# A change to a kernel

A Trainium2 kernel in Tile. Each change is traced through the code before it is run; then its result is given, and at the end why.

## The inputs

From the reference program:

~~~python
D_MODEL = 1024
BATCH = 1
SEQ = 2048
DEPTH = 1
D_MIX = D_MODEL
D_A = D_MIX // 2
D_B = D_MIX - D_A
CHUNK = 128
H_A = 4
HD_A = D_A // H_A
H_B = 4
HD_B = D_B // H_B
CONV_W = 31
D_FF = 4 * D_MODEL
IN_COLS = 2 * D_A + 2 * D_B
EPS = 1e-6
kernel_name = "hybrid_sgu_conformer_conv_block"
_drawn_inputs = setup_inputs
def setup_inputs(seed: int = 0) -> dict:
    key = jax.random.key(seed)
    ks = jax.random.split(key, 20)
    f32 = jnp.float32
    nrm = lambda k, shape, scale: jax.random.normal(k, shape, f32) * scale
    return {
        "x": jax.random.normal(ks[0], (BATCH, SEQ, D_MODEL), f32),
        "norm1_g": 1.0 + nrm(ks[1], (DEPTH, D_MODEL), 0.05),
        "w_in": nrm(ks[2], (DEPTH, D_MODEL, IN_COLS), D_MODEL ** -0.5),
        "sgu_ln_g": 1.0 + nrm(ks[3], (DEPTH, D_A), 0.05),
        "sgu_ln_b": nrm(ks[4], (DEPTH, D_A), 0.02),
        "sgu_w": nrm(ks[5], (DEPTH, H_A, CHUNK, CHUNK), CHUNK ** -0.5),
        "sgu_b": 1.0 + nrm(ks[6], (DEPTH, H_A, CHUNK), 0.1),
        "conv_w": nrm(ks[7], (DEPTH, CONV_W, D_B), CONV_W ** -0.5),
        "conv_b": nrm(ks[8], (DEPTH, D_B), 0.02),
        "conv_ln_g": 1.0 + nrm(ks[9], (DEPTH, D_B), 0.05),
        "conv_ln_b": nrm(ks[10], (DEPTH, D_B), 0.02),
        "w_out": nrm(ks[11], (DEPTH, D_MIX, D_MODEL), D_MIX ** -0.5),
        "norm2_g": 1.0 + nrm(ks[12], (DEPTH, D_MODEL), 0.05),
        "w_ff1": nrm(ks[13], (DEPTH, D_MODEL, D_FF), D_MODEL ** -0.5),
        "w_ff2": nrm(ks[14], (DEPTH, D_FF, D_MODEL), D_FF ** -0.5),
        "final_g": 1.0 + nrm(ks[15], (D_MODEL,), 0.05),
    }
def setup_inputs(seed=0):
    import zlib
    import numpy as np
    out = dict(_drawn_inputs(seed))
    spreads = {}
    factors = {'sgu_ln_g': 4.247,
     'sgu_ln_b': 24.792,
     'conv_b': 4.045,
     'conv_ln_b': 7.055,
     'conv_ln_g': 3.636,
     'sgu_b': 2.922}
    for name, (base, spread) in spreads.items():
        noise = np.random.default_rng([zlib.crc32(name.encode()), seed]).standard_normal(out[name].shape)
        drawn = base * np.exp(spread * noise) if base else spread * noise
        out[name] = __import__('jax').numpy.asarray(drawn.astype(out[name].dtype))
    for name, factor in factors.items():
        out[name] = (out[name] * factor).astype(out[name].dtype)
    return out
~~~

## The kernel

This version passes the check below.

~~~python
from contextlib import ExitStack
import concourse.bass as bass
import concourse.tile as tile
from concourse import mybir
from concourse.masks import make_identity
from concourse._compat import with_exitstack
F32 = mybir.dt.float32
F32R = mybir.dt.float32r
BF16 = mybir.dt.bfloat16
AF = mybir.ActivationFunctionType
ALU = mybir.AluOpType
P = 128
D = 1024
S = 2048
NB = 4
TB = 512
KD = D // P
NF = 32
TAPS = 31
HALO = TAPS - 1
EPS = 1e-6
V_G1, V_G2, V_LNG, V_LNB, V_CB, V_CG, V_CBE = 0, 8, 16, 20, 24, 28, 32
V_CW = 36
NV = V_CW + 4 * TAPS
@with_exitstack
def hybrid_block_kernel(
    ctx: ExitStack,
    tc: tile.TileContext,
    x: bass.AP,
    xt: bass.AP,
    w_ct: bass.AP,
    w_v: bass.AP,
    w_o: bass.AP,
    w_1: bass.AP,
    w_2: bass.AP,
    sgu_wt: bass.AP,
    sgu_b: bass.AP,
    vecs: bass.AP,
    final_g: bass.AP,
    out: bass.AP,
):
    nc = tc.nc
    const = ctx.enter_context(tc.tile_pool(name="const", bufs=1))
    main = ctx.enter_context(tc.tile_pool(name="main", bufs=31))
    t2 = ctx.enter_context(tc.tile_pool(name="t2", bufs=12))
    resid = ctx.enter_context(tc.tile_pool(name="resid", bufs=8))
    gpool = ctx.enter_context(tc.tile_pool(name="gpool", bufs=6))
    small = ctx.enter_context(tc.tile_pool(name="small", bufs=4))
    ps_mm = ctx.enter_context(tc.tile_pool(name="ps_mm", bufs=4, space=bass.MemoryType.PSUM))
    ps_cv = ctx.enter_context(tc.tile_pool(name="ps_cv", bufs=2, space=bass.MemoryType.PSUM))
    ps_tp = ctx.enter_context(tc.tile_pool(name="ps_tp", bufs=2, space=bass.MemoryType.PSUM))
    def big(name, dtype=F32):
        return main.tile([P, 1024], dtype, tag="big", name=name)
    def tmp(name, dtype=F32):
        return t2.tile([P, 512], dtype, tag="tmp", name=name)
    def mm_tile(name):
        return ps_mm.tile([P, 512], F32, tag="mm", name=name)
    def tp_tile(name):
        return ps_tp.tile([P, 512], F32, tag="tp", name=name)
    def split(src, hi, lo):
        nc.scalar.copy(hi, src)
        nc.gpsimd.tensor_tensor(lo, src, hi.bitcast(F32), op=ALU.subtract)
    def load_split(ap, name):
        raw = big(f"{name}_raw")
        nc.sync.dma_start(raw, ap)
        hi = big(f"{name}_hi", F32R)
        lo = big(f"{name}_lo", F32R)
        split(raw, hi, lo)
        return hi, lo
    def mm3(ps, terms):
        n = len(terms)
        for i, ((lh, ll), (rh, rl)) in enumerate(terms):
            nc.tensor.matmul(ps, lh, rh, start=(i == 0), stop=False)
            nc.tensor.matmul(ps, lh, rl, start=False, stop=False)
            nc.tensor.matmul(ps, ll, rh, start=False, stop=(i == n - 1))
    def pair(hl, sl):
        return hl[0][:, sl], hl[1][:, sl]
    ident = const.tile([P, P], F32, name="ident")
    make_identity(nc, ident)
    ones = const.tile([P, P], F32, name="ones")
    nc.vector.memset(ones, 1.0)
    nhalf = const.tile([P, 4], F32, name="nhalf")
    nc.vector.memset(nhalf, -0.5)
    vec = const.tile([P, NV], F32, name="vec")
    nc.sync.dma_start(vec, vecs)
    def v(off, j):
        return vec[:, off + j:off + j + 1]
    r1 = const.tile([P, 16], F32, name="r1")
    def rsqrt(dst, src, mul):
        ve = small.tile([P, 4], F32, tag="ve", name="ve")
        n = dst.shape[1]
        nc.vector.tensor_scalar(ve[:, :n], src, mul, EPS, op0=ALU.mult, op1=ALU.add)
        nc.gpsimd.tensor_tensor(dst, ve[:, :n], nhalf[:, :n], op=ALU.pow)
    def sumsq(dst, src):
        junk = t2.tile([P, 1024], BF16, tag="tmp", name="junk")
        nc.scalar.activation(junk, src, AF.Square, accum_out=dst)
    def norm1_stats(b):
        ss = small.tile([P, 4], F32, tag="ss", name="ss1")
        for i in range(4):
            xin = big("xin")
            nc.sync.dma_start(xin, x[(4 * b + i) * P:(4 * b + i + 1) * P, :])
            sumsq(ss[:, i:i + 1], xin)
        rsqrt(r1[:, 4 * b:4 * b + 4], ss, 1.0 / D)
    def make_h(b):
        ps = tp_tile("rbc")
        for i in range(4):
            dg = small.tile([P, P], F32, tag="dg", name="dg")
            nc.vector.tensor_scalar_mul(dg, ident, r1[:, 4 * b + i:4 * b + i + 1])
            nc.tensor.matmul(ps[:, i * P:(i + 1) * P], ones, dg, start=True, stop=True)
        h = []
        for kp in range(4):
            xk = big("xt")
            nc.sync.dma_start(xk, xt[b, kp].rearrange("p a t -> p (a t)"))
            hi, lo = big("h_hi", F32R), big("h_lo", F32R)
            for a in range(2):
                sl = slice(a * 512, a * 512 + 512)
                hf = tmp("hf")
                nc.vector.scalar_tensor_tensor(
                    hf, xk[:, sl], v(V_G1, 2 * kp + a), ps, op0=ALU.mult, op1=ALU.mult)
                split(hf, hi[:, sl], lo[:, sl])
                h.append((hi[:, sl], lo[:, sl]))
        return h
    def proj_cols(h, col, name):
        w = load_split(w_ct[col].rearrange("p k c -> p (k c)"), f"w{col}")
        ps = mm_tile(name)
        mm3(ps, [(pair(w, slice(k * P, k * P + P)), h[k]) for k in range(KD)])
        return ps
    prev_g = [None] * 4
    def stage_g(b, h, mix):
        for j in range(4):
            pg = proj_cols(h, 12 + j, "pg")
            sg = tmp("sg")
            nc.scalar.activation(sg, pg, AF.Sigmoid)
            pv = proj_cols(h, 8 + j, "pv")
            g = gpool.tile([P, HALO + TB], F32, tag="g", name="g")
            if b == 0:
                nc.gpsimd.memset(g[:, :HALO], 0.0)
            else:
                nc.gpsimd.tensor_copy(g[:, :HALO], prev_g[j][:, TB:])
            nc.vector.tensor_tensor(g[:, HALO:], pv, sg, op=ALU.mult)
            prev_g[j] = g
            conv(b, j, g, mix)
    def conv(b, j, g, mix):
        acc = ps_cv.tile([P, 512], F32, tag="cv", name="acc")
        c = tmp("c")
        cw = V_CW + j * TAPS
        nc.vector.tensor_scalar(
            acc, g[:, 0:TB], vec[:, cw:cw + 1], v(V_CB, j), op0=ALU.mult, op1=ALU.add)
        for k in range(1, TAPS):
            nc.vector.scalar_tensor_tensor(
                c if k == TAPS - 1 else acc, g[:, k:k + TB], vec[:, cw + k:cw + k + 1], acc,
                op0=ALU.mult, op1=ALU.add)
        pt = tp_tile("ct")
        st = small.tile([P, 4, 6], F32, tag="st", name="st")
        mv = small.tile([P, 4, 2], F32, tag="mv", name="mv")
        rs = small.tile([P, 4], F32, tag="rs", name="rs")
        ch = tmp("ch")
        for i in range(4):
            nc.tensor.transpose(pt[:, i * P:(i + 1) * P], c[:, i * P:(i + 1) * P], ident)
        for i in range(4):
            nc.vector.bn_stats(st[:, i, :], pt[:, i * P:(i + 1) * P])
            nc.vector.bn_aggr(mv[:, i, :], st[:, i, :])
        rsqrt(rs, mv[:, :, 1], 1.0)
        for i in range(4):
            nc.vector.tensor_scalar(
                ch[:, i * P:(i + 1) * P], pt[:, i * P:(i + 1) * P], mv[:, i, 0:1], rs[:, i:i + 1],
                op0=ALU.subtract, op1=ALU.mult)
        pb = tp_tile("cb")
        for i in range(4):
            nc.tensor.transpose(pb[:, i * P:(i + 1) * P], ch[:, i * P:(i + 1) * P], ident)
        y = tmp("y")
        nc.scalar.activation(y, pb, AF.Silu, scale=v(V_CG, j), bias=v(V_CBE, j))
        split(y, *mix[4 + j])
    def stage_v(b, h, mix):
        wv = []
        for kp in range(4):
            w = load_split(w_v[kp].rearrange("p a c -> p (a c)"), "wv")
            wv += [pair(w, slice(0, 512)), pair(w, slice(512, 1024))]
        vh = []
        for i in range(4):
            ps = mm_tile("pvv")
            mm3(ps, [((h[k][0][:, i * P:(i + 1) * P], h[k][1][:, i * P:(i + 1) * P]), wv[k])
                     for k in range(KD)])
            gv = tmp("gv")
            nc.scalar.activation(gv, ps, AF.Gelu)
            st = small.tile([P, 6], F32, tag="vst", name="vst")
            mv = small.tile([P, 2], F32, tag="vmv", name="vmv")
            rs = small.tile([P, 1], F32, tag="vrs", name="vrs")
            nc.vector.bn_stats(st, gv)
            nc.vector.bn_aggr(mv, st)
            rsqrt(rs, mv[:, 1:2], 1.0)
            vn = tmp("vn")
            nc.vector.tensor_scalar(
                vn, gv, mv[:, 0:1], rs, op0=ALU.subtract, op1=ALU.mult)
            vh.append(vn)
        for j in range(4):
            pu = proj_cols(h, j, "pu")
            u = tmp("u")
            nc.scalar.activation(u, pu, AF.Gelu)
            pm = tp_tile("sgu")
            for i in range(4):
                nc.tensor.matmul(
                    pm[:, i * P:(i + 1) * P], vh[i][:, j * P:(j + 1) * P], wt[:, j, :],
                    start=True, stop=True)
            pm3 = pm.rearrange("p (c t) -> p c t", t=P)
            nc.vector.scalar_tensor_tensor(
                pm3, pm3, v(V_LNG, j), cbias[:, j:j + 1, :].to_broadcast([P, 4, P]),
                op0=ALU.mult, op1=ALU.add)
            a = tmp("a")
            nc.vector.tensor_tensor(a, pm, u, op=ALU.mult)
            split(a, *mix[j])
    def mix_tiles():
        m = []
        for _ in range(4):
            hi, lo = big("m_hi", F32R), big("m_lo", F32R)
            for a in range(2):
                sl = slice(a * 512, a * 512 + 512)
                m.append((hi[:, sl], lo[:, sl]))
        return m
    def stage_o(b, mix):
        x2 = []
        for i in range(4):
            t = resid.tile([P, D], F32, tag="x2", name="x2")
            nc.sync.dma_start(t, x[(4 * b + i) * P:(4 * b + i + 1) * P, :])
            x2.append(t)
        for dh in range(2):
            wo = []
            for kp in range(4):
                w = load_split(w_o[dh, kp].rearrange("p a c -> p (a c)"), "wo")
                wo += [pair(w, slice(0, 512)), pair(w, slice(512, 1024))]
            for i in range(4):
                ps = mm_tile("po")
                mm3(ps, [((mix[k][0][:, i * P:(i + 1) * P], mix[k][1][:, i * P:(i + 1) * P]), wo[k])
                         for k in range(KD)])
                xs = x2[i][:, dh * 512:dh * 512 + 512]
                nc.vector.tensor_tensor(xs, ps, xs, op=ALU.add)
        return x2
    def stage_h(x2):
        h2 = []
        for i in range(4):
            ss = small.tile([P, 1], F32, tag="ss2", name="ss2")
            r2 = small.tile([P, 1], F32, tag="r2", name="r2")
            sumsq(ss, x2[i])
            rsqrt(r2, ss, 1.0 / D)
            t = big("h2")
            nc.scalar.activation(t, x2[i], AF.Copy, scale=r2)
            h2.append(t)
        ht = []
        for kp in range(4):
            hi, lo = big("h2_hi", F32R), big("h2_lo", F32R)
            for a in range(2):
                k = 2 * kp + a
                sl = slice(a * 512, a * 512 + 512)
                ps = tp_tile("ht")
                for i in range(4):
                    nc.tensor.transpose(
                        ps[:, i * P:(i + 1) * P], h2[i][:, k * P:(k + 1) * P], ident)
                nc.scalar.activation(hi[:, sl], ps, AF.Copy, scale=v(V_G2, k))
                nc.vector.scalar_tensor_tensor(
                    lo[:, sl], ps, v(V_G2, k), hi[:, sl].bitcast(F32),
                    op0=ALU.mult, op1=ALU.subtract)
                ht.append((hi[:, sl], lo[:, sl]))
        return ht
    CH = 2
    def load_w1(c):
        return [load_split(w_1[c * CH + f].rearrange("p k c -> p (k c)"), "w1") for f in range(CH)]
    def load_w2(c):
        return [load_split(w_2[c * CH + f], "w2") for f in range(CH)]
    def stage_f(half, x2s, hts):
        nchunk = NF // CH
        w1 = load_w1(0)
        for c in range(nchunk):
            w2 = load_w2(c)
            ft = []
            for t in range(2):
                fhi, flo = big("f_hi", F32R), big("f_lo", F32R)
                fk = []
                for f in range(CH):
                    ps = mm_tile("pf")
                    mm3(ps, [(pair(w1[f], slice(k * P, k * P + P)), hts[t][k]) for k in range(KD)])
                    r = tmp("r")
                    nc.scalar.activation(r, ps, AF.Relu)
                    fq = tmp("fq")
                    nc.vector.scalar_tensor_tensor(fq, ps, 0.0, r, op0=ALU.max, op1=ALU.mult)
                    sl = slice(f * 512, f * 512 + 512)
                    split(fq, fhi[:, sl], flo[:, sl])
                    fk.append((fhi[:, sl], flo[:, sl]))
                ft.append(fk)
            if c + 1 < nchunk:
                w1 = load_w1(c + 1)
            for t in range(2):
                for i in range(4):
                    for dh in range(2):
                        ps = mm_tile("py")
                        ds = slice(dh * 512, dh * 512 + 512)
                        mm3(ps, [(pair(ft[t][f], slice(i * P, (i + 1) * P)), pair(w2[f], ds))
                                 for f in range(CH)])
                        xs = x2s[t][i][:, ds]
                        nc.vector.tensor_tensor(xs, ps, xs, op=ALU.add)
                    if c == nchunk - 1:
                        finish(2 * half + t, i, x2s[t][i])
    def finish(b, i, x3):
        ss = small.tile([P, 1], F32, tag="ss3", name="ss3")
        r3 = small.tile([P, 1], F32, tag="r3", name="r3")
        sumsq(ss, x3)
        rsqrt(r3, ss, 1.0 / D)
        o = big("o")
        nc.vector.scalar_tensor_tensor(o, x3, r3, fg, op0=ALU.mult, op1=ALU.mult)
        nc.sync.dma_start(out[(4 * b + i) * P:(4 * b + i + 1) * P, :], o)
    norm1_stats(0)
    hs = {0: make_h(0)}
    wt = const.tile([P, 4, P], F32, name="wt")
    nc.sync.dma_start(wt, sgu_wt.rearrange("h s t -> s h t"))
    nc.gpsimd.affine_select(
        out=wt, in_=wt, pattern=[[0, 4], [1, P]], compare_op=ALU.is_ge, fill=0.0,
        base=0, channel_multiplier=-1)
    cbias = const.tile([P, 4, P], F32, name="cbias")
    nc.sync.dma_start(cbias, sgu_b.unsqueeze(0).to_broadcast([P, 4, P]))
    for j in range(4):
        ps = tp_tile("rowsum")
        nc.tensor.matmul(ps[:, :P], ones, wt[:, j, :], start=True, stop=True)
        nc.vector.scalar_tensor_tensor(
            cbias[:, j, :], ps[:, :P], v(V_LNB, j), cbias[:, j, :], op0=ALU.mult, op1=ALU.add)
    fg = const.tile([P, D], F32, name="fg")
    nc.sync.dma_start(fg, final_g.unsqueeze(0).to_broadcast([P, D]))
    for half in range(2):
        b0, b1 = 2 * half, 2 * half + 1
        if half:
            norm1_stats(b0)
            hs[b0] = make_h(b0)
        mix0 = mix_tiles()
        stage_g(b0, hs[b0], mix0)
        stage_v(b0, hs[b0], mix0)
        norm1_stats(b1)
        hs[b1] = make_h(b1)
        mix1 = mix_tiles()
        stage_g(b1, hs[b1], mix1)
        xa = stage_o(b0, mix0)
        stage_v(b1, hs[b1], mix1)
        h2a = stage_h(xa)
        xb = stage_o(b1, mix1)
        h2b = stage_h(xb)
        stage_f(half, [xa, xb], [h2a, h2b])
_INS = ["x", "xt", "w_ct", "w_v", "w_o", "w_1", "w_2", "sgu_wt", "sgu_b", "vecs", "final_g"]
def kernel(x, norm1_g, w_in, sgu_ln_g, sgu_ln_b, sgu_w, sgu_b, conv_w, conv_b,
           conv_ln_g, conv_ln_b, w_out, norm2_g, w_ff1, w_ff2, final_g):
    import numpy as np
    import concourse.bacc as bacc
    from concourse.bass_utils import run_bass_kernel_spmd
    def c(a):
        return np.ascontiguousarray(a)
    xs = np.asarray(x)[0]
    wi, wo = np.asarray(w_in)[0], np.asarray(w_out)[0]
    w1, w2 = np.asarray(w_ff1)[0], np.asarray(w_ff2)[0]
    def cols(a):
        return np.asarray(a)[0].reshape(-1, P).T
    cw = np.asarray(conv_w)[0].reshape(TAPS, 4, P).transpose(2, 1, 0).reshape(P, 4 * TAPS)
    arrays = {
        "x": c(xs),
        "xt": c(xs.reshape(NB, TB, 4, 2, P).transpose(0, 2, 4, 3, 1)),
        "w_ct": c(wi.reshape(KD, P, 16, P).transpose(2, 1, 0, 3)),
        "w_v": c(wi[:, 512:1024].reshape(4, 2, P, 512).transpose(0, 2, 1, 3)),
        "w_o": c(wo.reshape(4, 2, P, 2, 512).transpose(3, 0, 2, 1, 4)),
        "w_1": c(w1.reshape(KD, P, NF, P).transpose(2, 1, 0, 3)),
        "w_2": c(w2.reshape(NF, P, D)),
        "sgu_wt": c(np.asarray(sgu_w)[0].transpose(0, 2, 1)),
        "sgu_b": c(np.asarray(sgu_b)[0]),
        "vecs": c(np.concatenate(
            [cols(a) for a in (norm1_g, norm2_g, sgu_ln_g, sgu_ln_b, conv_b, conv_ln_g, conv_ln_b)]
            + [cw], axis=1)),
        "final_g": c(final_g),
    }
    nc = bacc.Bacc("TRN2", target_bir_lowering=False, num_devices=1)
    args, ins = [], {}
    for name in _INS:
        a = arrays[name]
        ins[f"in_{name}"] = a
        args.append(nc.dram_tensor(f"in_{name}", a.shape, mybir.dt.from_np(a.dtype), kind="ExternalInput").ap())
    o = nc.dram_tensor("out_0", (S, D), F32, kind="ExternalOutput").ap()
    with tile.TileContext(nc) as tc:
        hybrid_block_kernel(tc, *args, o)
    r = run_bass_kernel_spmd(nc, [ins], core_ids=[0])
    return r.results[0]["out_0"].reshape(1, S, D)
~~~

## The check

Each version is built for the chip and then run in the instruction-level simulator with its race detector on. The run must end, and the outputs must be finite and agree with the reference within bounds. A version can fail by a data race, a semaphore race, a deadlock, NaN or inf, wrong values, a read of memory that it has not written, or a refusal by the build. The simulator fills memory that was never written with NaN and refuses most reads of bytes that still belong to an earlier tile. Tile gives a tile its slot at its first write; tiles of one tag take their slots in the order in which the code first writes them, while other ready work may be reordered; a deadlock over slots is found when the kernel is built.

## Change 1, to the kernel above

~~~diff
--- before.py
+++ after.py
@@ -20,8 +20,18 @@
 HALO = TAPS - 1
 EPS = 1e-6
 V_G1, V_G2, V_LNG, V_LNB, V_CB, V_CG, V_CBE = 0, 8, 16, 20, 24, 28, 32
-V_CW = 36
+V_FG = 36
+V_CW = 44
 NV = V_CW + 4 * TAPS
+CH = 2
+W_SLOTS = 12
+A_SLOTS = 22
+G_SLOTS = 6
+T_SLOTS = 9
+AHEAD = 5
+BG = 7
+BG_F = 3
+CONV_LAG = 2
 @with_exitstack
 def hybrid_block_kernel(
     ctx: ExitStack,
@@ -36,167 +46,231 @@
     sgu_wt: bass.AP,
     sgu_b: bass.AP,
     vecs: bass.AP,
-    final_g: bass.AP,
     out: bass.AP,
 ):
     nc = tc.nc
     const = ctx.enter_context(tc.tile_pool(name="const", bufs=1))
-    main = ctx.enter_context(tc.tile_pool(name="main", bufs=31))
-    t2 = ctx.enter_context(tc.tile_pool(name="t2", bufs=12))
+    wpool = ctx.enter_context(tc.tile_pool(name="wpool", bufs=W_SLOTS))
+    act = ctx.enter_context(tc.tile_pool(name="act", bufs=A_SLOTS))
     resid = ctx.enter_context(tc.tile_pool(name="resid", bufs=8))
-    gpool = ctx.enter_context(tc.tile_pool(name="gpool", bufs=6))
+    gpool = ctx.enter_context(tc.tile_pool(name="gpool", bufs=G_SLOTS))
+    t2 = ctx.enter_context(tc.tile_pool(name="t2", bufs=T_SLOTS))
     small = ctx.enter_context(tc.tile_pool(name="small", bufs=4))
     ps_mm = ctx.enter_context(tc.tile_pool(name="ps_mm", bufs=4, space=bass.MemoryType.PSUM))
     ps_cv = ctx.enter_context(tc.tile_pool(name="ps_cv", bufs=2, space=bass.MemoryType.PSUM))
     ps_tp = ctx.enter_context(tc.tile_pool(name="ps_tp", bufs=2, space=bass.MemoryType.PSUM))
-    def big(name, dtype=F32):
-        return main.tile([P, 1024], dtype, tag="big", name=name)
     def tmp(name, dtype=F32):
         return t2.tile([P, 512], dtype, tag="tmp", name=name)
     def mm_tile(name):
         return ps_mm.tile([P, 512], F32, tag="mm", name=name)
     def tp_tile(name):
         return ps_tp.tile([P, 512], F32, tag="tp", name=name)
+    def act_pair(name):
+        return (act.tile([P, 1024], F32R, tag="act", name=f"{name}_hi"),
+                act.tile([P, 1024], F32R, tag="act", name=f"{name}_lo"))
     def split(src, hi, lo):
         nc.scalar.copy(hi, src)
         nc.gpsimd.tensor_tensor(lo, src, hi.bitcast(F32), op=ALU.subtract)
-    def load_split(ap, name):
-        raw = big(f"{name}_raw")
-        nc.sync.dma_start(raw, ap)
-        hi = big(f"{name}_hi", F32R)
-        lo = big(f"{name}_lo", F32R)
-        split(raw, hi, lo)
-        return hi, lo
+    def halves(pair):
+        return [(pair[0][:, a * 512:a * 512 + 512], pair[1][:, a * 512:a * 512 + 512])
+                for a in range(2)]
     def mm3(ps, terms):
         n = len(terms)
         for i, ((lh, ll), (rh, rl)) in enumerate(terms):
             nc.tensor.matmul(ps, lh, rh, start=(i == 0), stop=False)
             nc.tensor.matmul(ps, lh, rl, start=False, stop=False)
             nc.tensor.matmul(ps, ll, rh, start=False, stop=(i == n - 1))
-    def pair(hl, sl):
+    def cut(hl, sl):
         return hl[0][:, sl], hl[1][:, sl]
+    def blk(hl, k):
+        return cut(hl, slice(k * P, k * P + P))
+    def col_ap(c):
+        return w_ct[c].rearrange("p k c -> p (k c)")
+    stream = []
+    order_g = [c for j in range(4) for c in (12 + j, 8 + j)]
+    def plan_g():
+        stream.extend(col_ap(c) for c in order_g)
+    def plan_v():
+        stream.extend(w_v[kp].rearrange("p a c -> p (a c)") for kp in range(4))
+        stream.extend(col_ap(j) for j in range(4))
+    def plan_o():
+        stream.extend(w_o[d].rearrange("p k c -> p (k c)") for d in range(KD))
+    def plan_f():
+        for c in range(NF // CH):
+            stream.extend(w_1[c * CH + f].rearrange("p k c -> p (k c)") for f in range(CH))
+            stream.extend(w_2[c * CH + f] for f in range(CH))
+    loaded = []
+    taken = [0]
+    def prefetch(n):
+        while len(loaded) < min(taken[0] + n, len(stream)):
+            hi = wpool.tile([P, 1024], F32R, tag="w", name="w_hi")
+            lo = wpool.tile([P, 1024], F32R, tag="w", name="w_lo")
+            nc.sync.dma_start(lo, stream[len(loaded)].bitcast(F32R))
+            split(lo.bitcast(F32), hi, lo)
+            loaded.append((hi, lo))
+    def next_w():
+        prefetch(AHEAD)
+        taken[0] += 1
+        return loaded[taken[0] - 1]
     ident = const.tile([P, P], F32, name="ident")
     make_identity(nc, ident)
     ones = const.tile([P, P], F32, name="ones")
     nc.vector.memset(ones, 1.0)
-    nhalf = const.tile([P, 4], F32, name="nhalf")
+    nhalf = const.tile([P, 1], F32, name="nhalf")
     nc.vector.memset(nhalf, -0.5)
     vec = const.tile([P, NV], F32, name="vec")
     nc.sync.dma_start(vec, vecs)
     def v(off, j):
         return vec[:, off + j:off + j + 1]
-    r1 = const.tile([P, 16], F32, name="r1")
-    def rsqrt(dst, src, mul):
+    def rsqrt(dst, src, mul, ve):
+        nc.vector.tensor_scalar(ve, src, mul, EPS, op0=ALU.mult, op1=ALU.add)
+        nc.gpsimd.tensor_tensor(dst, ve, nhalf.to_broadcast(list(dst.shape)), op=ALU.pow)
+    waiting, chains, tails = [], [], []
+    def conv_chain(j, g, done):
+        acc = ps_cv.tile([P, 512], F32, tag="cv", name="acc")
+        cw = V_CW + j * TAPS
+        nc.vector.tensor_scalar(
+            acc, g[:, 0:TB], vec[:, cw:cw + 1], v(V_CB, j), op0=ALU.mult, op1=ALU.add)
+        yield
+        c = None
+        for k in range(1, TAPS):
+            if k == TAPS - 1:
+                c = tmp("c")
+            nc.vector.scalar_tensor_tensor(
+                acc if c is None else c, g[:, k:k + TB], vec[:, cw + k:cw + k + 1], acc,
+                op0=ALU.mult, op1=ALU.add)
+            yield
+        tails.append([CONV_LAG, conv_tail(j, c, done)])
+    def conv_tail(j, c, done):
+        pt = tp_tile("ct")
+        st = small.tile([P, 4, 6], F32, tag="st", name="st")
+        mv = small.tile([P, 4, 2], F32, tag="mv", name="mv")
+        rs = small.tile([P, 4], F32, tag="rs", name="rs")
         ve = small.tile([P, 4], F32, tag="ve", name="ve")
-        n = dst.shape[1]
-        nc.vector.tensor_scalar(ve[:, :n], src, mul, EPS, op0=ALU.mult, op1=ALU.add)
-        nc.gpsimd.tensor_tensor(dst, ve[:, :n], nhalf[:, :n], op=ALU.pow)
-    def sumsq(dst, src):
-        junk = t2.tile([P, 1024], BF16, tag="tmp", name="junk")
-        nc.scalar.activation(junk, src, AF.Square, accum_out=dst)
+        ch = tmp("ch")
+        for i in range(4):
+            nc.tensor.transpose(pt[:, i * P:(i + 1) * P], c[:, i * P:(i + 1) * P], ident)
+        for i in range(4):
+            nc.vector.bn_stats(st[:, i, :], pt[:, i * P:(i + 1) * P])
+            nc.vector.bn_aggr(mv[:, i, :], st[:, i, :])
+        rsqrt(rs, mv[:, :, 1], 1.0, ve)
+        for i in range(4):
+            nc.vector.tensor_scalar(
+                ch[:, i * P:(i + 1) * P], pt[:, i * P:(i + 1) * P], mv[:, i, 0:1], rs[:, i:i + 1],
+                op0=ALU.subtract, op1=ALU.mult)
+        yield
+        pb = tp_tile("cb")
+        for i in range(4):
+            nc.tensor.transpose(pb[:, i * P:(i + 1) * P], ch[:, i * P:(i + 1) * P], ident)
+        y = gpool.tile([P, HALO + TB], F32, tag="g", name="y")
+        nc.scalar.activation(y[:, :TB], pb, AF.Silu, scale=v(V_CG, j), bias=v(V_CBE, j))
+        done(j, y[:, :TB])
+    def step(n):
+        for t in list(tails):
+            t[0] -= 1
+            if t[0] <= 0:
+                if next(t[1], 0) == 0:
+                    tails.remove(t)
+        for _ in range(n):
+            while len(chains) < 2 and waiting:
+                chains.append(waiting.pop(0))
+            if not chains:
+                return
+            ch = chains.pop(0)
+            if next(ch, 0) != 0:
+                chains.append(ch)
+    def flush():
+        while waiting or chains or tails:
+            step(BG)
     def norm1_stats(b):
         ss = small.tile([P, 4], F32, tag="ss", name="ss1")
-        for i in range(4):
-            xin = big("xin")
+        ve = small.tile([P, 4], F32, tag="ve", name="ve")
+        r1 = small.tile([P, 4], F32, tag="r1", name="r1")
+        for i in range(4):
+            xin = wpool.tile([P, 1024], F32, tag="w", name="xin")
             nc.sync.dma_start(xin, x[(4 * b + i) * P:(4 * b + i + 1) * P, :])
-            sumsq(ss[:, i:i + 1], xin)
-        rsqrt(r1[:, 4 * b:4 * b + 4], ss, 1.0 / D)
+            junk = t2.tile([P, 1024], BF16, tag="tmp", name="junk")
+            nc.scalar.activation(junk, xin, AF.Square, accum_out=ss[:, i:i + 1])
+        rsqrt(r1, ss, 1.0 / D, ve)
+        return r1
+    def spread(r):
+        ps = tp_tile("rbc")
+        dg = tmp("dg")
+        for i in range(4):
+            nc.vector.tensor_scalar_mul(dg[:, i * P:(i + 1) * P], ident, r[:, i:i + 1])
+        nc.tensor.matmul(ps, ones, dg, start=True, stop=True)
+        return ps
     def make_h(b):
-        ps = tp_tile("rbc")
-        for i in range(4):
-            dg = small.tile([P, P], F32, tag="dg", name="dg")
-            nc.vector.tensor_scalar_mul(dg, ident, r1[:, 4 * b + i:4 * b + i + 1])
-            nc.tensor.matmul(ps[:, i * P:(i + 1) * P], ones, dg, start=True, stop=True)
+        ps = spread(norm1_stats(b))
         h = []
         for kp in range(4):
-            xk = big("xt")
-            nc.sync.dma_start(xk, xt[b, kp].rearrange("p a t -> p (a t)"))
-            hi, lo = big("h_hi", F32R), big("h_lo", F32R)
-            for a in range(2):
-                sl = slice(a * 512, a * 512 + 512)
+            for a, hl in enumerate(halves(act_pair("h"))):
                 hf = tmp("hf")
+                nc.sync.dma_start(hf, xt[b, kp, :, a, :])
                 nc.vector.scalar_tensor_tensor(
-                    hf, xk[:, sl], v(V_G1, 2 * kp + a), ps, op0=ALU.mult, op1=ALU.mult)
-                split(hf, hi[:, sl], lo[:, sl])
-                h.append((hi[:, sl], lo[:, sl]))
+                    hf, hf, v(V_G1, 2 * kp + a), ps, op0=ALU.mult, op1=ALU.mult)
+                split(hf, *hl)
+                h.append(hl)
         return h
-    def proj_cols(h, col, name):
-        w = load_split(w_ct[col].rearrange("p k c -> p (k c)"), f"w{col}")
+    def proj_cols(h, name):
+        w = next_w()
         ps = mm_tile(name)
-        mm3(ps, [(pair(w, slice(k * P, k * P + P)), h[k]) for k in range(KD)])
+        mm3(ps, [(blk(w, k), h[k]) for k in range(KD)])
         return ps
-    prev_g = [None] * 4
-    def stage_g(b, h, mix):
+    prev = [None] * 4
+    def stage_g(b, h, done):
         for j in range(4):
-            pg = proj_cols(h, 12 + j, "pg")
+            pg = proj_cols(h, "pg")
             sg = tmp("sg")
             nc.scalar.activation(sg, pg, AF.Sigmoid)
-            pv = proj_cols(h, 8 + j, "pv")
+            step(BG)
+            pv = proj_cols(h, "pv")
             g = gpool.tile([P, HALO + TB], F32, tag="g", name="g")
             if b == 0:
                 nc.gpsimd.memset(g[:, :HALO], 0.0)
             else:
-                nc.gpsimd.tensor_copy(g[:, :HALO], prev_g[j][:, TB:])
+                nc.gpsimd.tensor_copy(g[:, :HALO], prev[j])
             nc.vector.tensor_tensor(g[:, HALO:], pv, sg, op=ALU.mult)
-            prev_g[j] = g
-            conv(b, j, g, mix)
-    def conv(b, j, g, mix):
-        acc = ps_cv.tile([P, 512], F32, tag="cv", name="acc")
-        c = tmp("c")
-        cw = V_CW + j * TAPS
-        nc.vector.tensor_scalar(
-            acc, g[:, 0:TB], vec[:, cw:cw + 1], v(V_CB, j), op0=ALU.mult, op1=ALU.add)
-        for k in range(1, TAPS):
-            nc.vector.scalar_tensor_tensor(
-                c if k == TAPS - 1 else acc, g[:, k:k + TB], vec[:, cw + k:cw + k + 1], acc,
-                op0=ALU.mult, op1=ALU.add)
-        pt = tp_tile("ct")
-        st = small.tile([P, 4, 6], F32, tag="st", name="st")
-        mv = small.tile([P, 4, 2], F32, tag="mv", name="mv")
-        rs = small.tile([P, 4], F32, tag="rs", name="rs")
-        ch = tmp("ch")
-        for i in range(4):
-            nc.tensor.transpose(pt[:, i * P:(i + 1) * P], c[:, i * P:(i + 1) * P], ident)
-        for i in range(4):
-            nc.vector.bn_stats(st[:, i, :], pt[:, i * P:(i + 1) * P])
-            nc.vector.bn_aggr(mv[:, i, :], st[:, i, :])
-        rsqrt(rs, mv[:, :, 1], 1.0)
-        for i in range(4):
-            nc.vector.tensor_scalar(
-                ch[:, i * P:(i + 1) * P], pt[:, i * P:(i + 1) * P], mv[:, i, 0:1], rs[:, i:i + 1],
-                op0=ALU.subtract, op1=ALU.mult)
-        pb = tp_tile("cb")
-        for i in range(4):
-            nc.tensor.transpose(pb[:, i * P:(i + 1) * P], ch[:, i * P:(i + 1) * P], ident)
-        y = tmp("y")
-        nc.scalar.activation(y, pb, AF.Silu, scale=v(V_CG, j), bias=v(V_CBE, j))
-        split(y, *mix[4 + j])
+            if b < NB - 1:
+                prev[j] = small.tile([P, HALO], F32, tag="halo", name="halo", bufs=8)
+                nc.gpsimd.tensor_copy(prev[j], g[:, TB:])
+            waiting.append(conv_chain(j, g, done))
+            step(BG)
+    def new_mix():
+        return [None] * KD
+    def mix_part(mix, first):
+        for kp in range(2):
+            mix[first + 2 * kp:first + 2 * kp + 2] = halves(act_pair("m"))
     def stage_v(b, h, mix):
-        wv = []
+        ps = [mm_tile("pvv") for _ in range(4)]
         for kp in range(4):
-            w = load_split(w_v[kp].rearrange("p a c -> p (a c)"), "wv")
-            wv += [pair(w, slice(0, 512)), pair(w, slice(512, 1024))]
+            w = halves(next_w())
+            for i in range(4):
+                for a in range(2):
+                    k = 2 * kp + a
+                    (lh, ll), (rh, rl) = cut(h[k], slice(i * P, i * P + P)), w[a]
+                    nc.tensor.matmul(ps[i], lh, rh, start=(k == 0), stop=False)
+                    nc.tensor.matmul(ps[i], lh, rl, start=False, stop=False)
+                    nc.tensor.matmul(ps[i], ll, rh, start=False, stop=(k == KD - 1))
+            step(BG)
         vh = []
         for i in range(4):
-            ps = mm_tile("pvv")
-            mm3(ps, [((h[k][0][:, i * P:(i + 1) * P], h[k][1][:, i * P:(i + 1) * P]), wv[k])
-                     for k in range(KD)])
             gv = tmp("gv")
-            nc.scalar.activation(gv, ps, AF.Gelu)
+            nc.scalar.activation(gv, ps[i], AF.Gelu)
             st = small.tile([P, 6], F32, tag="vst", name="vst")
             mv = small.tile([P, 2], F32, tag="vmv", name="vmv")
             rs = small.tile([P, 1], F32, tag="vrs", name="vrs")
+            ve = small.tile([P, 1], F32, tag="vve", name="vve")
             nc.vector.bn_stats(st, gv)
             nc.vector.bn_aggr(mv, st)
-            rsqrt(rs, mv[:, 1:2], 1.0)
+            rsqrt(rs, mv[:, 1:2], 1.0, ve)
             vn = tmp("vn")
             nc.vector.tensor_scalar(
                 vn, gv, mv[:, 0:1], rs, op0=ALU.subtract, op1=ALU.mult)
             vh.append(vn)
-        for j in range(4):
-            pu = proj_cols(h, j, "pu")
-            u = tmp("u")
-            nc.scalar.activation(u, pu, AF.Gelu)
+        mix_part(mix, 0)
+        late = []
+        def gate(j, u):
             pm = tp_tile("sgu")
             for i in range(4):
                 nc.tensor.matmul(
@@ -206,109 +280,110 @@
             nc.vector.scalar_tensor_tensor(
                 pm3, pm3, v(V_LNG, j), cbias[:, j:j + 1, :].to_broadcast([P, 4, P]),
                 op0=ALU.mult, op1=ALU.add)
-            a = tmp("a")
-            nc.vector.tensor_tensor(a, pm, u, op=ALU.mult)
-            split(a, *mix[j])
-    def mix_tiles():
-        m = []
-        for _ in range(4):
-            hi, lo = big("m_hi", F32R), big("m_lo", F32R)
-            for a in range(2):
-                sl = slice(a * 512, a * 512 + 512)
-                m.append((hi[:, sl], lo[:, sl]))
-        return m
-    def stage_o(b, mix):
-        x2 = []
-        for i in range(4):
-            t = resid.tile([P, D], F32, tag="x2", name="x2")
-            nc.sync.dma_start(t, x[(4 * b + i) * P:(4 * b + i + 1) * P, :])
-            x2.append(t)
-        for dh in range(2):
-            wo = []
-            for kp in range(4):
-                w = load_split(w_o[dh, kp].rearrange("p a c -> p (a c)"), "wo")
-                wo += [pair(w, slice(0, 512)), pair(w, slice(512, 1024))]
-            for i in range(4):
-                ps = mm_tile("po")
-                mm3(ps, [((mix[k][0][:, i * P:(i + 1) * P], mix[k][1][:, i * P:(i + 1) * P]), wo[k])
-                         for k in range(KD)])
-                xs = x2[i][:, dh * 512:dh * 512 + 512]
-                nc.vector.tensor_tensor(xs, ps, xs, op=ALU.add)
-        return x2
-    def stage_h(x2):
-        h2 = []
-        for i in range(4):
-            ss = small.tile([P, 1], F32, tag="ss2", name="ss2")
-            r2 = small.tile([P, 1], F32, tag="r2", name="r2")
-            sumsq(ss, x2[i])
-            rsqrt(r2, ss, 1.0 / D)
-            t = big("h2")
-            nc.scalar.activation(t, x2[i], AF.Copy, scale=r2)
-            h2.append(t)
+            nc.vector.tensor_tensor(u, pm, u, op=ALU.mult)
+            split(u, *mix[j])
+        for j in range(4):
+            pu = proj_cols(h, "pu")
+            u = tmp("u")
+            nc.scalar.activation(u, pu, AF.Gelu)
+            if late:
+                gate(*late.pop())
+            late.append((j, u))
+            step(BG)
+        return lambda: gate(*late.pop())
+    def put_mix(mix):
+        def done(j, y):
+            split(y, *mix[4 + j])
+        return done
+    def rms_begin():
+        return {"acc": None, "sq": None}
+    def rms_add(state, src):
+        sq = tmp("sq")
+        nc.scalar.activation(sq, src, AF.Square)
+        if state["acc"] is None:
+            state["acc"] = sq
+        else:
+            nc.gpsimd.tensor_tensor(state["acc"], state["acc"], sq, op=ALU.add)
+    def rms_end(state):
+        ps = tp_tile("ssum")
+        for i in range(4):
+            nc.tensor.matmul(ps[:, i:i + 1], state["acc"][:, i * P:(i + 1) * P], ones[:, 0:1],
+                             start=True, stop=True)
+        ve = small.tile([P, 4], F32, tag="ve", name="ve")
+        r = small.tile([P, 4], F32, tag="r1", name="r")
+        rsqrt(r, ps[:, 0:4], 1.0 / D, ve)
+        return spread(r)
+    def load_resid(b):
+        xr = []
+        for kp in range(4):
+            t = resid.tile([P, 1024], F32, tag="xr", name="xr")
+            nc.sync.dma_start(t, xt[b, kp].rearrange("p a t -> p (a t)"))
+            xr += [t[:, 0:512], t[:, 512:1024]]
+        return xr
+    def stage_o(b, mix, xr):
+        sums = rms_begin()
+        for d in range(KD):
+            w = next_w()
+            ps = mm_tile("po")
+            mm3(ps, [(blk(w, k), mix[k]) for k in range(KD)])
+            nc.vector.tensor_tensor(xr[d], ps, xr[d], op=ALU.add)
+            rms_add(sums, xr[d])
+            step(BG)
+        return sums
+    def stage_h(xr, sums):
+        rb = rms_end(sums)
         ht = []
         for kp in range(4):
-            hi, lo = big("h2_hi", F32R), big("h2_lo", F32R)
-            for a in range(2):
+            for a, hl in enumerate(halves(act_pair("h2"))):
                 k = 2 * kp + a
-                sl = slice(a * 512, a * 512 + 512)
-                ps = tp_tile("ht")
-                for i in range(4):
-                    nc.tensor.transpose(
-                        ps[:, i * P:(i + 1) * P], h2[i][:, k * P:(k + 1) * P], ident)
-                nc.scalar.activation(hi[:, sl], ps, AF.Copy, scale=v(V_G2, k))
+                hf = tmp("hf")
                 nc.vector.scalar_tensor_tensor(
-                    lo[:, sl], ps, v(V_G2, k), hi[:, sl].bitcast(F32),
-                    op0=ALU.mult, op1=ALU.subtract)
-                ht.append((hi[:, sl], lo[:, sl]))
+                    hf, xr[k], v(V_G2, k), rb, op0=ALU.mult, op1=ALU.mult)
+                split(hf, *hl)
+                ht.append(hl)
         return ht
-    CH = 2
-    def load_w1(c):
-        return [load_split(w_1[c * CH + f].rearrange("p k c -> p (k c)"), "w1") for f in range(CH)]
-    def load_w2(c):
-        return [load_split(w_2[c * CH + f], "w2") for f in range(CH)]
-    def stage_f(half, x2s, hts):
+    def stage_f(half, xrs, hts):
         nchunk = NF // CH
-        w1 = load_w1(0)
+        sums = [rms_begin(), rms_begin()]
         for c in range(nchunk):
-            w2 = load_w2(c)
+            w1 = [next_w() for _ in range(CH)]
             ft = []
             for t in range(2):
-                fhi, flo = big("f_hi", F32R), big("f_lo", F32R)
                 fk = []
+                pairs = [hl for _ in range(CH // 2) for hl in halves(act_pair("f"))]
                 for f in range(CH):
                     ps = mm_tile("pf")
-                    mm3(ps, [(pair(w1[f], slice(k * P, k * P + P)), hts[t][k]) for k in range(KD)])
+                    mm3(ps, [(blk(w1[f], k), hts[t][k]) for k in range(KD)])
                     r = tmp("r")
                     nc.scalar.activation(r, ps, AF.Relu)
-                    fq = tmp("fq")
-                    nc.vector.scalar_tensor_tensor(fq, ps, 0.0, r, op0=ALU.max, op1=ALU.mult)
-                    sl = slice(f * 512, f * 512 + 512)
-                    split(fq, fhi[:, sl], flo[:, sl])
-                    fk.append((fhi[:, sl], flo[:, sl]))
+                    hl = pairs[f]
+                    nc.vector.scalar_tensor_tensor(r, ps, 0.0, r, op0=ALU.max, op1=ALU.mult)
+                    split(r, *hl)
+                    fk.append(hl)
+                    step(BG_F)
                 ft.append(fk)
-            if c + 1 < nchunk:
-                w1 = load_w1(c + 1)
+            w2 = [next_w() for _ in range(CH)]
             for t in range(2):
-                for i in range(4):
-                    for dh in range(2):
-                        ps = mm_tile("py")
-                        ds = slice(dh * 512, dh * 512 + 512)
-                        mm3(ps, [(pair(ft[t][f], slice(i * P, (i + 1) * P)), pair(w2[f], ds))
-                                 for f in range(CH)])
-                        xs = x2s[t][i][:, ds]
-                        nc.vector.tensor_tensor(xs, ps, xs, op=ALU.add)
+                for d in range(KD):
+                    ps = mm_tile("py")
+                    mm3(ps, [(blk(w2[f], d), ft[t][f]) for f in range(CH)])
+                    nc.vector.tensor_tensor(xrs[t][d], ps, xrs[t][d], op=ALU.add)
                     if c == nchunk - 1:
-                        finish(2 * half + t, i, x2s[t][i])
-    def finish(b, i, x3):
-        ss = small.tile([P, 1], F32, tag="ss3", name="ss3")
-        r3 = small.tile([P, 1], F32, tag="r3", name="r3")
-        sumsq(ss, x3)
-        rsqrt(r3, ss, 1.0 / D)
-        o = big("o")
-        nc.vector.scalar_tensor_tensor(o, x3, r3, fg, op0=ALU.mult, op1=ALU.mult)
-        nc.sync.dma_start(out[(4 * b + i) * P:(4 * b + i + 1) * P, :], o)
-    norm1_stats(0)
+                        rms_add(sums[t], xrs[t][d])
+                    if d % 4 == 3:
+                        step(BG_F)
+                if c == nchunk - 1:
+                    finish(2 * half + t, xrs[t], sums[t])
+    def finish(b, xr, sums):
+        rb = rms_end(sums)
+        for k in range(KD):
+            nc.vector.scalar_tensor_tensor(
+                xr[k], xr[k], v(V_FG, k), rb, op0=ALU.mult, op1=ALU.mult)
+            nc.sync.dma_start(out[k * P:(k + 1) * P, b * TB:(b + 1) * TB], xr[k])
+    plan_g(); plan_v(); plan_g(); plan_o(); plan_v(); plan_g(); plan_o(); plan_f()
+    plan_v(); plan_g(); plan_o(); plan_v(); plan_o(); plan_f()
     hs = {0: make_h(0)}
+    prefetch(3)
     wt = const.tile([P, 4, P], F32, name="wt")
     nc.sync.dma_start(wt, sgu_wt.rearrange("h s t -> s h t"))
     nc.gpsimd.affine_select(
@@ -321,27 +396,53 @@
         nc.tensor.matmul(ps[:, :P], ones, wt[:, j, :], start=True, stop=True)
         nc.vector.scalar_tensor_tensor(
             cbias[:, j, :], ps[:, :P], v(V_LNB, j), cbias[:, j, :], op0=ALU.mult, op1=ALU.add)
-    fg = const.tile([P, D], F32, name="fg")
-    nc.sync.dma_start(fg, final_g.unsqueeze(0).to_broadcast([P, D]))
-    for half in range(2):
-        b0, b1 = 2 * half, 2 * half + 1
-        if half:
-            norm1_stats(b0)
-            hs[b0] = make_h(b0)
-        mix0 = mix_tiles()
-        stage_g(b0, hs[b0], mix0)
-        stage_v(b0, hs[b0], mix0)
-        norm1_stats(b1)
-        hs[b1] = make_h(b1)
-        mix1 = mix_tiles()
-        stage_g(b1, hs[b1], mix1)
-        xa = stage_o(b0, mix0)
-        stage_v(b1, hs[b1], mix1)
-        h2a = stage_h(xa)
-        xb = stage_o(b1, mix1)
-        h2b = stage_h(xb)
-        stage_f(half, [xa, xb], [h2a, h2b])
-_INS = ["x", "xt", "w_ct", "w_v", "w_o", "w_1", "w_2", "sgu_wt", "sgu_b", "vecs", "final_g"]
+    mix = [new_mix() for _ in range(NB)]
+    xr = [None] * NB
+    sums = [None] * NB
+    kept = {}
+    def with_part(b):
+        def done(j, y):
+            if mix[b][4] is None:
+                mix_part(mix[b], 4)
+            put_mix(mix[b])(j, y)
+        return done
+    def keep(j, y):
+        kept[j] = y
+    stage_g(0, hs[0], with_part(0))
+    hs[1] = make_h(1)
+    fin = stage_v(0, hs[0], mix[0])
+    stage_g(1, hs[1], with_part(1))
+    fin()
+    xr[0] = load_resid(0)
+    sums[0] = stage_o(0, mix[0], xr[0])
+    hs[2] = make_h(2)
+    fin = stage_v(1, hs[1], mix[1])
+    stage_g(2, hs[2], keep)
+    fin()
+    h2a = stage_h(xr[0], sums[0])
+    xr[1] = load_resid(1)
+    sums[1] = stage_o(1, mix[1], xr[1])
+    h2b = stage_h(xr[1], sums[1])
+    stage_f(0, xr[0:2], [h2a, h2b])
+    hs[2] = make_h(2)
+    fin = stage_v(2, hs[2], mix[2])
+    hs[3] = make_h(3)
+    stage_g(3, hs[3], with_part(3))
+    fin()
+    mix_part(mix[2], 4)
+    for j in range(4):
+        put_mix(mix[2])(j, kept[j])
+    xr[2] = load_resid(2)
+    sums[2] = stage_o(2, mix[2], xr[2])
+    fin = stage_v(3, hs[3], mix[3])
+    h2a = stage_h(xr[2], sums[2])
+    fin()
+    flush()
+    xr[3] = load_resid(3)
+    sums[3] = stage_o(3, mix[3], xr[3])
+    h2b = stage_h(xr[3], sums[3])
+    stage_f(1, xr[2:4], [h2a, h2b])
+_INS = ["x", "xt", "w_ct", "w_v", "w_o", "w_1", "w_2", "sgu_wt", "sgu_b", "vecs"]
 def kernel(x, norm1_g, w_in, sgu_ln_g, sgu_ln_b, sgu_w, sgu_b, conv_w, conv_b,
            conv_ln_g, conv_ln_b, w_out, norm2_g, w_ff1, w_ff2, final_g):
     import numpy as np
@@ -360,15 +461,14 @@
         "xt": c(xs.reshape(NB, TB, 4, 2, P).transpose(0, 2, 4, 3, 1)),
         "w_ct": c(wi.reshape(KD, P, 16, P).transpose(2, 1, 0, 3)),
         "w_v": c(wi[:, 512:1024].reshape(4, 2, P, 512).transpose(0, 2, 1, 3)),
-        "w_o": c(wo.reshape(4, 2, P, 2, 512).transpose(3, 0, 2, 1, 4)),
+        "w_o": c(wo.reshape(KD, P, KD, P).transpose(2, 1, 0, 3)),
         "w_1": c(w1.reshape(KD, P, NF, P).transpose(2, 1, 0, 3)),
         "w_2": c(w2.reshape(NF, P, D)),
         "sgu_wt": c(np.asarray(sgu_w)[0].transpose(0, 2, 1)),
         "sgu_b": c(np.asarray(sgu_b)[0]),
         "vecs": c(np.concatenate(
             [cols(a) for a in (norm1_g, norm2_g, sgu_ln_g, sgu_ln_b, conv_b, conv_ln_g, conv_ln_b)]
-            + [cw], axis=1)),
-        "final_g": c(final_g),
+            + [np.asarray(final_g).reshape(-1, P).T, cw], axis=1)),
     }
     nc = bacc.Bacc("TRN2", target_bir_lowering=False, num_devices=1)
     args, ins = [], {}
@@ -376,8 +476,8 @@
         a = arrays[name]
         ins[f"in_{name}"] = a
         args.append(nc.dram_tensor(f"in_{name}", a.shape, mybir.dt.from_np(a.dtype), kind="ExternalInput").ap())
-    o = nc.dram_tensor("out_0", (S, D), F32, kind="ExternalOutput").ap()
+    o = nc.dram_tensor("out_0", (D, S), F32, kind="ExternalOutput").ap()
     with tile.TileContext(nc) as tc:
         hybrid_block_kernel(tc, *args, o)
     r = run_bass_kernel_spmd(nc, [ins], core_ids=[0])
-    return r.results[0]["out_0"].reshape(1, S, D)
+    return c(r.results[0]["out_0"].T).reshape(1, S, D)
~~~

### Trace

1. The hunks, in order.
- Constants: `V_CW` moves to 44, `V_FG = 36` enters, and slot counts and step sizes are added.
- Pools: `main` (31) becomes `wpool` (12, tag "w") and `act` (22, tag "act"). `t2` goes from 12 to 9, and `gpool` stays at 6.
- Weights: `load_split` becomes a `stream` list with `prefetch` and `next_w`. The DMA lands in `lo`, and `split` works in place.
- Convolution: it becomes generators `conv_chain` and `conv_tail`, driven by `step`. `y` moves to tag "g".
- Norm: `norm1_stats`, `spread` and `make_h` are rewritten.
- `stage_g` and `stage_v`: halo tiles (8) are added, `stage_v` holds four PSUM tiles at once, and the last gate is returned as `fin`.
- `stage_o`, `stage_h`, `stage_f`, `finish`: they work on transposed data, with square sums through `ones`.
- Driver: the order is interleaved, with `with_part`, `keep` and one `flush`.
- Host: `w_o` layout, `vecs`, and a transposed output.

2. Is the weight order right? The stages run g0 v0 g1 o0 v1 g2 o1 f0 v2 g3 o2 v3 o3 f1. The plan is g v g o v g o f v g o v o f, which is identical. `stage_f` takes two w1 then two w2 per c, as `plan_f` lists them. This closes.

3. Space, per partition, with small tiles rounded to 32 bytes: act 22*4096 = 90112; wpool 49152; resid 32768; gpool 6*2176 = 13056; t2 9*2048 = 18432. That makes 203520. Const is 512+512+32+672+2048+2048 = 5824. Small is 384+128+512+512+1024 = 2560. The total is 211904, against about 212,800. It fits by about 900 bytes.

4. Are weight slots enough? `prefetch(AHEAD)` runs before `taken` rises, so at most five pairs are untaken or just taken, plus one held. At the second `w2`, `w2[0]` is held and five more are loaded: 12 tiles of 12. At `make_h(1)` four untaken pairs hold 8, and `xin` cycles through the other 4. This closes.

5. Are act slots enough? Before the first `gate`, h0 holds 8, h1 holds 8 and mix[0][4], [5] hold 2. If mix[0][6], [7] were also held the count would be 20, and `gate(0)` makes 22. `gate(2)` comes after `proj_cols` for j = 3, the last read of h0. `stage_f` holds 16 for h2 plus f pairs, at most 22 if three pairs overlap. No cycle appears here.

6. Operand legality. `stream[...].bitcast(F32R)` into an F32R tile is no cast, so a DMA issued from SP is allowed. GpSimd touches only `ve`, `nhalf`, `sq`, `lo` and halos, all SBUF. VectorE reads `ps[:, 0:4]` from PSUM as its one tensor input. `spread` writes 512 fp32 columns, exactly one bank. All are legal by the Trainium skill's PSUM rules (PSUM — Partial Sum Buffer).

7. Who writes `mix[0][4..7]` before `stage_o(0)` reads them? Only `done(j, y)` at the end of `conv_tail`, reached through `step`. No `flush()` stands before `sums[0] = stage_o(0, mix[0], xr[0])`, so the generators have to be counted. A chain needs 32 `next` calls: one for the first tap, 30 for the rest, and a 32nd that runs `tails.append([CONV_LAG, conv_tail(j, c, done)])`. A tail appended in step s has t = 1 at s+1. It runs its first part at s+2 and stops at `yield`. It runs `done` at s+3. Chains run two at a time, alternating, 7 calls a step.

8. g0, chains c0..c3. The very first step finds nothing.
- After j=0: c0 = 7.
- j=1: c0 = 14, then c0 = 18, c1 = 3.
- j=2: c0 = 21, c1 = 7; then 25 and 10.
- j=3: 28 and 14; then c0 reaches 32, c1 = 17, and tail 0 is appended.

Seven active steps are 49 calls = 32 + 17, which agrees.

9. v0, kp = 0..3: (c1, c2) = (21, 3), (24, 7), (28, 10), (31, 14). Tail 0 runs `done` at kp = 2, and `mix_part(mix[0], 4)` makes the four tiles. Then:
- j=0: c1 = 32, tail 1 is appended, c2 = 17, c3 = 3.
- j=1: 21, 6.
- j=2: 24, 10.
- j=3: 28, 13, and tail 1 runs `done`.

Total 15*7 = 105 = 64+28+13, which agrees.

10. g1, new chains n0, n1 and so on.
- j=0, first step: c3 = 17, c2 = 31. Second: c2 = 32, tail 2 is appended, c3 = 20, n0 = 3.
- j=1, first: c3 = 24, n0 = 6. Second: tail 2 first part; n0 = 10, c3 = 27.
- j=2, first: tail 2 `done` writes mix[0][6]; c3 = 31, n0 = 13. Check: 20*7 = 140 = 96+31+13.
- j=2, second: n0 = 14, c3 = 32, tail 3 is appended with lag 2.
- j=3, first: tail 3 at 1. Second: tail 3 at 0, so only the first part runs, up to `yield` after `ch`.

g1 ends here with `done(3, ...)` not yet called.

11. Does anything call it before the read? The next lines are `fin()`, which only runs `gate(3)` and writes mix[0][3], and `load_resid(0)`, which has no `step`. Then `stage_o` at d = 0 does `mm3(ps, [(blk(w, k), mix[k]) for k in range(KD)])` with k = 7, and only afterwards `step(BG)`. That step runs `split(y, *mix[4 + j])` for j = 3. So the matmuls of d = 0 read mix[0][7] before any instruction writes it. Tile orders by code order, so the later split becomes a write after that read, not its source.

12. What do those bytes hold? mix[0][6] and mix[0][7] are halves of one hi/lo pair. The pair got its slots at mix[0][6]'s split in g1 j=2, so the build has an address and no reason to stop. First writes before it: h0 8, h1 8, mix[0][4..5] 2, mix[0][0..1] 2, mix[0][2..3] 2, which is 22 of 22 slots. The pair for 6 and 7 is therefore the 23rd and 24th tile and takes slots freed by h0. Columns 512 to 1023 still hold h0 data, bytes of an earlier tile that this tile never wrote. The simulator refuses such a read.

13. Remaining places: `gpool`. The four `kept` y tiles stay live through `stage_g(3)`, leaving 2 slots for four g tiles. Does g for j=2 deadlock? Chain 0's taps depend on g0, its accumulator and a tmp slot for `c`, none of them on the new g, so they can run and free g0. g for j=3 can take a slot once `put_mix(mix[2])(j, kept[j])` has read a kept tile, which does not wait on that g. No cycle follows from the printed dependencies, though this is tight.

14. Tmp slots: `vh` 4, late `u` 1, `sg` 1, two `c` and one `ch` give 9 of 9. The chains end in different steps, so the peak is 8 or 9. `done` for b = 1 ends before `stage_o(1)`: g1 leaves 95 calls and o0 plus v1 supply 112, with g2's eight steps for the tails. For b = 3 `flush()` guards it. Only b = 0 is one step short.

15. Weighing. The read of mix[0][7] in the first projection of `stage_o(0)` is fixed by Python trace order, so it happens on every schedule. The gpool tightness is only possible and would be met at build. The forecast is a read of another tile's leftover bytes.

Verdict before the run: it reads memory that it has not written, or goes out of bounds (chance of passing: 4 in 100).

### Result

The version was refused by the build.

~~~text
ValueError: only gpsimd can initiate dmas that cast (dtypes that differ, or float32r to float32r), but attempted to cast in_=AP(tensor=DRamTensorHandle(name='in_w_ct', shape=VecI64([16, 128, 8, 128]), dtype=dt.float32r, base_partition=0, manual_sbuf_range=None, manual_base_name=None, donated_from=None), offset=1572864, ap=[[1024, 128], [1, 1024]], const_val=None, runtime_checks=(), dep_tracking_offset=None) to out=AP(tensor=Tile(name='w_lo_173', shape=VecI64([128, 1024]), dtype=dt.float32r, base_partition=0, manual_sbuf_range=None, manual_base_name=None, donated_from=None), offset=0, ap=[[1024, 128], [1, 1024]], const_val=None, runtime_checks=(), dep_tracking_offset=None)
  line 481, in kernel: hybrid_block_kernel(tc, *args, o)
  line 386, in hybrid_block_kernel: prefetch(3)
  line 108, in prefetch: nc.sync.dma_start(lo, stream[len(loaded)].bitcast(F32R))
~~~

## Trying a fix

The message refuses float32r to float32r on a DMA not issued by gpsimd. Lines 386 and 108 are `prefetch(3)` and the `nc.sync.dma_start` in `prefetch`. Offset 1572864 = 12*131072 names `w_ct[12]`, the first entry of `order_g`. The change's `.bitcast(F32R)` and F32R destination set it off; every other printed DMA is plain F32. The repair needs a plain F32 load with both matmul operands still produced as F32R. A separate raw tile of tag "w" does that; `AHEAD` becomes 4, because one held pair plus five ahead already fill 12 slots. Steps 10 and 11 of the trace also show `mix[0][7]` read one `step` early; one `step(BG)` before `stage_o(0)` supplies its write.

~~~diff
--- before.py
+++ after.py
@@ -29,5 +29,5 @@
 G_SLOTS = 6
 T_SLOTS = 9
-AHEAD = 5
+AHEAD = 4
 BG = 7
 BG_F = 3
@@ -104,8 +104,9 @@
     def prefetch(n):
         while len(loaded) < min(taken[0] + n, len(stream)):
+            raw = wpool.tile([P, 1024], F32, tag="w", name="w_raw")
             hi = wpool.tile([P, 1024], F32R, tag="w", name="w_hi")
             lo = wpool.tile([P, 1024], F32R, tag="w", name="w_lo")
-            nc.sync.dma_start(lo, stream[len(loaded)].bitcast(F32R))
-            split(lo.bitcast(F32), hi, lo)
+            nc.sync.dma_start(raw, stream[len(loaded)])
+            split(raw, hi, lo)
             loaded.append((hi, lo))
     def next_w():
@@ -414,4 +415,5 @@
     stage_g(1, hs[1], with_part(1))
     fin()
+    step(BG)
     xr[0] = load_resid(0)
     sums[0] = stage_o(0, mix[0], xr[0])
~~~

The weight DMA becomes F32 to F32, and both halves of each pair come from compute writes. The worst case is one held pair, three loaded pairs, and raw, hi and lo of the fourth: 11 of 12 slots. Space is unchanged. The added step runs `done(3)` for block 0 before its read. What remains is the tight "g" and "tmp" slot order, with `kept` and `sums` held across stages, and whatever build refusal the first one hid. Chance of passing: 77 in 100.

The patched version passed the check.

The run confirms that the build accepts the plain F32 load and that no later check objects; it was not run on a chip. The patch cures the refusal, and the added `step(BG)` puts the write of mix[0][7] before its read, although no run tested either hunk alone. It gives up the landing in `lo` and one pair of look-ahead. The top of `stage_o` was another place for the step.

## Why change 1 failed

The deciding rule stands in the Trainium skill too (DMA: Bandwidth & Descriptors): a float32r source is read as float32, so a float32r destination always casts, and a cast is for gpsimd's queue only. Before the change the sync queue filled the F32 tile `raw = big(f"{name}_raw")`, and compute engines wrote `hi` and `lo` in `split`.

The second fault has its own rule. Tile orders a read after the writes that the code traces before it, and a later write cannot become its source. Before the change `conv` ran whole inside `stage_g`, so each mix part was written before `stage_o` was traced.

On a chip. The build refuses this version, so no program exists and nothing reaches a chip.

The trace in hindsight. Step 6 went wrong: "`stream[...].bitcast(F32R)` into an F32R tile is no cast, so a DMA issued from SP is allowed." It compared dtype names only. The cast row of the skill's DMA table, held against the printed `dma_start`, settles it before any run. The step's list of what GpSimd touches is also incomplete: among others, `split` hands it `src` and `hi` too, `rsqrt` has it write `dst`, and it works on `wt` and on the first and last columns of `g`. All of these lie in SBUF, and its finding that GpSimd stays out of PSUM stands.

Steps 7 to 11 recount correctly: `done` for the fourth tail of b = 0 comes in the step after the matmuls of d = 0. That second fault is real in the trace order, but no run showed it, since the build stopped earlier and the patched version already had the extra step. The forecast ranked this read first, although a refusal by the build precedes any simulated read.

Step 3's 211904 bytes and step 4's 12 tiles also recount correctly. Step 14 leaves out the tile that `sums[0]` holds in tag "tmp" from `stage_o(0)` until `stage_h`, across v1 and g2. Its list then comes to 10 for 9 slots. That is no cycle, because a `c` is freed by its transposes, which do not wait for `ch`; the patched version was built with the same 9 slots.

To carry over. When a change makes a DMA land directly in a float32r tile, check the issuing queue against the cast rule: a bitcast of the source to float32r does not make the transfer a plain copy on the sync queue.
